# A change to a kernel

A Trainium2 kernel in Tile for eight cores. Each change is traced through the code before it is run; then its result is given, and at the end why.

## The inputs

From the reference program:

~~~python
D_MODEL = 1024
BATCH = 1
SEQ = 512
DEPTH = 2
GRID_W = 64
EPS = 1e-6
Q_BLOCK = 128
ROPE_THETA = 10000.0
NEG_INF = -1e30
N_GROUPS = 4
GROUP_WIDTH = D_MODEL // N_GROUPS
MIX_WIDTH = N_GROUPS * GROUP_WIDTH
D_FF = 256 * ((8 * D_MODEL // 3 + 255) // 256)
NA_HEAD_DIM = 64
NA_HEADS = GROUP_WIDTH // NA_HEAD_DIM
NA_KH = 8
NA_KW = 16
MLA_HEADS = 4
MLA_V = GROUP_WIDTH // MLA_HEADS
MLA_NOPE = 64
MLA_ROPE = 32
MLA_Q_RANK = D_MODEL // 4
MLA_KV_RANK = D_MODEL // 8
DIFF_HEADS = 4
DIFF_V = GROUP_WIDTH // DIFF_HEADS
DIFF_QK = DIFF_V // 2
GQA_HEADS = 4
GQA_KV_HEADS = 2
GQA_DIM = GROUP_WIDTH // GQA_HEADS
T5_BUCKETS = 32
T5_MAX_DIST = 128
A_IN = 3 * NA_HEADS * NA_HEAD_DIM
B_IN = MLA_Q_RANK + MLA_KV_RANK + MLA_ROPE
C_IN = 3 * DIFF_HEADS * DIFF_V
D_IN = (GQA_HEADS + 2 * GQA_KV_HEADS) * GQA_DIM
IN_WIDTH = A_IN + B_IN + C_IN + D_IN
IN_SPLITS = [A_IN, A_IN + B_IN, A_IN + B_IN + C_IN]
kernel_name = 'hybrid_parallel_heads_encoder'
~~~

The reference program's inputs, by name, type and shape, before any split over the cores:

~~~text
x: bfloat16 [1, 512, 1024]
ffn1_norm: bfloat16 [2, 1024]
ffn1_w_gate: bfloat16 [2, 1024, 2816]
ffn1_w_up: bfloat16 [2, 1024, 2816]
ffn1_w_down: bfloat16 [2, 2816, 1024]
mix_norm: bfloat16 [2, 1024]
w_in: bfloat16 [2, 1024, 2464]
na_q_norm: bfloat16 [2, 64]
na_k_norm: bfloat16 [2, 64]
na_rpb: bfloat16 [2, 4, 15, 31]
na_beta: bfloat16 [2, 256]
mla_q_lat_norm: bfloat16 [2, 256]
mla_w_uq: bfloat16 [2, 256, 384]
mla_kv_lat_norm: bfloat16 [2, 128]
mla_w_ukv: bfloat16 [2, 128, 512]
mla_q_norm: bfloat16 [2, 96]
mla_k_norm: bfloat16 [2, 96]
mla_beta: bfloat16 [2, 256]
diff_q_norm: bfloat16 [2, 32]
diff_k_norm: bfloat16 [2, 32]
diff_lambda: bfloat16 [2, 4, 32]
diff_subln: bfloat16 [2, 64]
gqa_q_norm: bfloat16 [2, 64]
gqa_k_norm: bfloat16 [2, 64]
gqa_beta: bfloat16 [2, 256]
w_out: bfloat16 [2, 1024, 1024]
ffn2_norm: bfloat16 [2, 1024]
ffn2_w_gate: bfloat16 [2, 1024, 2816]
ffn2_w_up: bfloat16 [2, 1024, 2816]
ffn2_w_down: bfloat16 [2, 2816, 1024]
final_norm: bfloat16 [2, 1024]
t5_bias: bfloat16 [32, 4]
~~~

## The kernel

This version passes the check below. Parts that the changes do not touch are left out, as marked.

~~~python
import math
from contextlib import ExitStack
import ml_dtypes
import numpy as np
import concourse.bass as bass
import concourse.tile as tile
from concourse import mybir
BF = mybir.dt.bfloat16
F32 = mybir.dt.float32
HF = mybir.dt.float16
AF = mybir.ActivationFunctionType
ALU = mybir.AluOpType
AX = mybir.AxisListType
GROUPS = [list(range(8))]
EPS = 1e-6
DEPTH = 2
FS = 352
FT = [(0, 128), (128, 128), (256, 96)]
OV, OL, INW = 1536, 2304, 2720
BLOCKS = [(1952, 2464, 512), (0, 512, 0), (1184, 1696, 1024), (768, 1184, OL), (512, 768, OV), (1696, 1952, OV + 256)]
# ... lines 21 to 45 left out
def _tables():
# ... lines 47 to 49 left out
    mla = np.zeros((8, 4, 32, 2, 2, 32), np.float32)
    gqa = np.zeros((8, 4, 32, 2, 2, 64), np.float32)
    inv = np.exp(-math.log(10000.0) * np.arange(0, 32, 2, dtype=np.float32) / 32).astype(np.float32)
    for r in range(8):
# ... lines 54 to 57 left out
        for qt in range(2):
# ... lines 59 to 70 left out
        ):
            mla[r, :, :, :, cs] = v.reshape(2, 32, 32).transpose(1, 0, 2)[None]
# ... lines 73 to 79 left out
    mla = np.stack([mla * np.float32(96**0.5), mla], 5)
# ... lines 81 to 83 left out
    red = [same / 256]
    for tt in range(2):
        red.append((p[:, None] % 32 == 16 * tt + p[None] % 16).astype(np.float32) / 4)
    sel = np.zeros((128, 2, 32), np.float32)
    for tt in range(2):
        sel[p, tt, 16 * tt + p % 16] = 0.5
    return dict(
        onehot=onehot, flags=flags, mask=mask, sel=sel, blk=same / 1024, red=np.stack(red, 1),
        mla=mla.reshape(8, 128, 256), gqa=gqa.reshape(8, 128, 512),
    )
def kernel(tc: tile.TileContext, ins: dict, outs: list) -> None:
# ... lines 95 to 100 left out
    c_mla = f32c("c_mla", T["mla"])
    c_gqa = f32c("c_gqa", T["gqa"])
    c_blk = f32c("c_blk", T["blk"])
    c_red = f32c("c_red", T["red"])
    c_sel = nc.inline_tensor(_bf(T["sel"]), name="c_sel")
    c_id = nc.inline_tensor(_bf(np.eye(128)), name="c_ident")
    d5 = nc.dram_tensor("d5_rows", [128 * 2048], BF)
    dna = [nc.dram_tensor(f"dna_rows{l}", [128 * 3072], BF) for l in range(DEPTH)]
    pid = nc.sync.partition_id()
    es = ExitStack()
    with es:
        W = es.enter_context(tc.sbuf_pool(name="W", bufs=1))
        K = es.enter_context(tc.sbuf_pool(name="K", bufs=1))
        wk = es.enter_context(tc.sbuf_pool(name="wk", bufs=2))
        w1 = es.enter_context(tc.sbuf_pool(name="w1", bufs=1))
        PG = es.enter_context(tc.psum_pool(name="PG", bufs=3))
        PD = es.enter_context(tc.psum_pool(name="PD", bufs=2))
        PM = es.enter_context(tc.psum_pool(name="PM", bufs=3))
        def psum(pool, shape, dt, tag):
            return pool.tile(shape, dt, name=tag, tag=tag)
        def behind(*engines):
            st = ExitStack()
            for e in engines:
                prev = next((i for i in reversed(nc.cur_bb.bb.instructions) if i.engine == e), None)
                if prev is not None:
                    st.enter_context(tc.issue_after(prev))
            return st
        PE, DVE, ACT, POOL = (
            mybir.EngineType.PE, mybir.EngineType.DVE, mybir.EngineType.Activation, mybir.EngineType.Pool,
# ... lines 130 to 132 left out
        gate = []
        def wload(dst, src, depth=2):
            i = nc.sync.dma_start(out=dst, in_=src)
            while gate:
                tc.add_manual_dep(i.ins, gate.pop().ins.name, SYNC, reason="bulk loads stay out of the exchanges' way")
            if len(inflight) >= depth:
                tc.add_manual_dep(i.ins, inflight[-depth].ins.name, SYNC, reason="bulk loads in flight")
            inflight.append(i)
        def load_ffn(l, w):
            g = W.tile([128, 8, FS], BF, name=f"wg{l}{w}", tag="wg", bufs=2)
            u = W.tile([128, 8, FS], BF, name=f"wu{l}{w}", tag="wu", bufs=2)
            d = W.tile([128, 3, 1024], BF, name=f"wd{l}{w}", tag="wd", bufs=2)
            def go():
                for t, key in ((g, f"ffn{w}_w_gate"), (u, f"ffn{w}_w_up")):
                    src = ins[key][l].rearrange("(k p) f -> p k f", k=8)
                    for j in range(2):
                        wload(t[:, 4 * j : 4 * j + 4, :], src[:, 4 * j : 4 * j + 4, :], 2 if l or w == 2 else 4)
                        if l == j == 0 and w == 1 and t is g:
# ... lines 151 to 157 stand in the diff
        def load_mix(l):
            wi = W.tile([128, 8, INW], BF, name="w_in_sb", tag="w_in_sb")
            uq = W.tile([128, 2, 384], BF, name="w_uq_sb", tag="w_uq_sb")
            ukv = W.tile([128, 512], BF, name="w_ukv_sb", tag="w_ukv_sb")
            def go(blocks, depth=2):
                src = ins["w_in"][l].rearrange("(k p) f -> p k f", k=8)
                for a, b, o in blocks:
                    for j in range(2):
                        wload(wi[:, 4 * j : 4 * j + 4, o : o + b - a], src[:, 4 * j : 4 * j + 4, a:b], depth)
                        for _ in range(3):
                            next(early, None)
            def go_dup():
                two = lambda o: wi[:, :, o : o + 128].rearrange("p k (i x) -> p k i x", i=2)
                one = lambda o: wi[:, :, o : o + 64].unsqueeze(2).to_broadcast([128, 8, 2, 64])
# ... lines 172 to 178 left out
            def go_out(depth=2):
                wo = M[1] = W.tile([128, 8, 1024], BF, name="w_out_sb", tag="w_out_sb")
# ... lines 181 to 185 left out
            M = [wi, None, uq, ukv, go, go_up, go_out, go_dup]
            return M
        ld = lambda dst, src: nc.sync.dma_start(out=dst, in_=src)
        xb = wk.tile([128, 2, 256], BF, name="xb", tag="xg0", bufs=1)
# ... lines 190 to 194 left out
        ident = K.tile([128, 128], BF, name="ident")
        blk = K.tile([128, 128], F32, name="blk")
        ld(blk[:], c_blk[:])
        grow = K.tile([16, 128], BF, name="grow")
        F = {}
        F[0, 1] = load_ffn(0, 1)
        F[0, 1][3]()
# ... lines 202 to 210 stand in the diff
        nc.vector.memset(mh[:], -0.5)
        sel = K.tile([128, 2, 32], BF, name="sel")
        wm = K.tile([128, 2], BF, name="wm")
        for i, v in enumerate((1 / 256, 1 / 128)):
            nc.vector.memset(wm[:, i : i + 1], v)
        cE = K.tile([128, 5], F32, name="cE")
        for i, v in enumerate((64 * EPS, 32 * EPS, 96 * EPS, 1.0, EPS)):
            nc.vector.memset(cE[:, i : i + 1], v)
        G2 = w1.tile([64, 128], BF, name="grow2")
        nc.vector.memset(G2[:], 1.0)
# ... lines 221 to 226 stand in the diff
        rg = w1.tile([128, 2, 2, 2, 64], F32, name="rg", tag="rg")
        gm = w1.tile([128, 2, 2, DEPTH, 32], BF, name="gm")
        gg = w1.tile([128, 2, 2, DEPTH, 64], BF, name="gg")
        rp = w1.tile([128, DEPTH, 465], BF, name="rp")
        lp = w1.tile([128, DEPTH, 4, 32], BF, name="lp")
        gf = K.tile([128, DEPTH, 256], BF, name="gf")
        def early_loads():
            ld(sel[:], c_sel[:])
            ld(t5[:], ins["t5_bias"][:, :])
# ... lines 236 to 243 left out
            yield ld(
                G2[48:56, 0:64], ins["diff_subln"][:, :].unsqueeze(1).to_broadcast([2, 4, 64])
            )
            yield g2(48, 8, 64, 64, ins["gqa_beta"].rearrange("l (h d) -> (l h) d", d=64))
            for i, qk in enumerate("qk"):
                yield g2(56 + 2 * i, 2, 0, 64, ins[f"na_{qk}_norm"][:, :])
                yield ld(
                    G2[56 + 2 * i : 58 + 2 * i, 64:128].rearrange("l (m f) -> l m f", m=2),
                    ins[f"diff_{qk}_norm"][:, :].unsqueeze(1).to_broadcast([2, 2, 32]),
                )
                yield g2(60 + 2 * i, 2, 0, 64, ins[f"mla_{qk}_norm"][:, 0:64])
            for i, qk in enumerate("qk"):
                yield ld(gm[:, 0, i], ins[f"mla_{qk}_norm"][:, 64:96].unsqueeze(0).to_broadcast([128, DEPTH, 32]))
                yield ld(gg[:, 0, i], ins[f"gqa_{qk}_norm"][:, :].unsqueeze(0).to_broadcast([128, DEPTH, 64]))
        early = early_loads()
        def rope_loads():
            ld(rm[:], c_mla[bass.ds(pid, 1), :, :].rearrange("o p (h s i f) -> (o p) h s i f", h=2, s=2, i=2))
            ld(rg[:], c_gqa[bass.ds(pid, 1), :, :].rearrange("o p (h s i f) -> (o p) h s i f", h=2, s=2, i=2))
# ... lines 262 to 266 left out
        def bias_loads():
            ld(fl[:], c_flags[bass.ds(pid, 1), :, :].rearrange("o b x -> (o b) x"))
            ld(oh[:], c_oh[bass.ds(pid, 1), :, :].rearrange("o b x -> (o b) x"))
            ld(rp[:], ins["na_rpb"].rearrange("l o a b -> o l (a b)").to_broadcast([128, DEPTH, 465]))
        def late_loads():
            ld(mk[:], c_mask[bass.ds(pid, 1), :, :, :].rearrange("o p q c -> (o p) q c"))
            ld(lp[:], ins["diff_lambda"][:, :, :].unsqueeze(0).to_broadcast([128, DEPTH, 4, 32]))
            for c in range(4):
                ld(
                    gf[32 * c : 32 * c + 32],
                    ins["final_norm"][:, 256 * c : 256 * c + 256].unsqueeze(0).to_broadcast([32, DEPTH, 256]),
                )
        def gc(name, l):
            o, n = {"ffn1": (8 * l, 8), "mix": (16 + 8 * l, 8), "ffn2": (32 + 8 * l, 8), "lat": (48 + 3 * l, 3),
                    "y0": (56 + 4 * l, 4), "y1": (64 + 4 * l, 4)}[name]
            return gcol[:, o : o + n]
        gx = K.tile([128, DEPTH, 2], F32, name="gx")
        nlam = K.tile([128, DEPTH], F32, name="nlam")
        B5 = K.tile([128, 2, 512], BF, name="B5")
        BN = [K.tile([128, 2, 512], BF, name=f"BN{l}") for l in range(DEPTH)]
        MTa = K.tile([128, DEPTH, 2, 2, 2, 32], HF, name="MT")
        GTa = K.tile([128, DEPTH, 2, 2, 2, 64], HF, name="GT")
        MT = [MTa[:, l] for l in range(DEPTH)]
        GT = [GTa[:, l] for l in range(DEPTH)]
        sT = [K.tile([128, 8, 96], HF, name=f"sT{h}") for h in range(2)]
        sM = K.tile([96, 8, 2, 48], HF, name="sM")
        pads = [w1.tile([128, 15, 128], BF, name=f"pad{l}", tag=f"pad{l}") for l in range(DEPTH)]
        frow = w1.tile([128, 1024], BF, name="frow", tag="frow")
# ... lines 295 to 299 left out
        def setup_pads(l):
            if True:
                rv = rp[:, l, :].rearrange("p (a b) -> p a b", a=15)
                nc.vector.tensor_scalar(pads[l][:, :, 48:79], rv, fl[:, 0:1], None, op0=ALU.mult)
# ... lines 304 to 311 stand in the diff
                nc.scalar.copy(frow[:, 512 * j : 512 * j + 512], fp[:])
        def scratch_write(l):
            ld(
                bass.AP(tensor=dna[l], offset=0, ap=[[16 * 3072 + 128, 8], [3073, 16], [1, 1920]]),
# ... lines 316 to 319 left out
        raws = {}
        def scratch_read(l):
            raws[l] = w1.tile([128, 2, 512], BF, name=f"rawN{l}", tag=f"pad{l}")
            for qt in range(2):
                ld(
                    raws[l][:, qt].rearrange("p (r c) -> p r c", r=8),
                    bass.AP(tensor=dna[l], offset=7 * 128 + 63 - 32 * qt, ap=[[3072, 128], [128, 8], [1, 64]]),
                )
            if l == 0:
                raws["5"] = w1.tile([128, 2, 512], BF, name="raw5", tag="frow")
                ld(raws["5"][:], bass.AP(tensor=d5, offset=511, ap=[[2048, 128], [-32, 2], [1, 512]]))
        def setup_gains():
            gps = psum(PM, [128, 64], BF, "m")
            nc.tensor.transpose(gps[:], G2[:], ident[0:64, 0:64])
            nc.vector.tensor_copy(gcol[:, 16:80], gps[:])
            for i, r, p0, p1, s in (
                (0, 56, 0, 64, 8.0), (0, 56, 64, 128, 32**0.5), (1, 60, 0, 64, 96**0.5), (1, 60, 64, 128, 1.0),
            ):
                nc.vector.scalar_tensor_tensor(
                    gx[p0:p1, :, i], gcol[p0:p1, 16 + r : 18 + r], s, gcol[p0:p1, 18 + r : 20 + r], op0=ALU.mult, op1=ALU.mult
                )
            for l in range(DEPTH):
                y1 = gc("y1", l)[0:64]
                nc.vector.tensor_scalar(y1, y1, 0.2 + 0.6 * math.exp(-0.3 * l), None, op0=ALU.mult)
        def setup_ropes():
            for i in range(2):
                for cs in range(2):
                    for tab, gn, rt, w in ((MTa, gm, rm, 32), (GTa, gg, rg, 64)):
                        nc.vector.tensor_tensor(
                            tab[:, :, :, cs, i, :], rt[:, :, cs, i, :].unsqueeze(1).to_broadcast([128, DEPTH, 2, w]),
                            gn[:, cs, i].unsqueeze(2).to_broadcast([128, DEPTH, 2, w]), op=ALU.mult,
# ... lines 351 to 355 left out
        def setup_na(l):
            for qt in range(2):
                for hf in range(2):
                    mv = mk[:, qt, 32 * hf : 32 * hf + 32].rearrange("p (t a) -> p t a", t=2)
                    nc.vector.tensor_tensor(
                        in_order(BN[l], qt, hf), keys(raws[l], qt, hf), mv.unsqueeze(2).to_broadcast([128, 2, 8, 16]), op=ALU.add
                    )
        def setup_b5():
            for qt in range(2):
                for hf in range(2):
                    nc.scalar.copy(in_order(B5, qt, hf), keys(raws["5"], qt, hf))
        def setup_lam():
            pr = w1.tile([128, DEPTH, 2, 32], F32, name="lpr")
            lv = lp[:].rearrange("p l (i j) f -> p l i j f", j=2)
            nc.vector.tensor_tensor(pr[:], lv[:, :, :, 0, :], lv[:, :, :, 1, :], op=ALU.mult)
            ls = w1.tile([128, DEPTH, 2], F32, name="ls")
            nc.vector.tensor_reduce(ls[:], pr[:], axis=AX.X, op=ALU.add)
            le = w1.tile([128, DEPTH, 2], F32, name="le")
            nc.scalar.activation(le[:], ls[:], AF.Exp)
            for l in range(DEPTH):
                li = 0.8 - 0.6 * math.exp(-0.3 * l)
                nc.vector.scalar_tensor_tensor(
                    nlam[:, l : l + 1], le[:, l, 1:2], -li, le[:, l, 0:1], op0=ALU.add, op1=ALU.subtract
# ... lines 379 to 381 left out
        def rsqrt_act(dst, src, n):
            t = wk.tile([128, n], F32, name="lnv", tag=f"lnv{n}")
            nc.scalar.activation(t[:], src, AF.Ln)
            nc.scalar.activation(dst, t[:], AF.Exp, scale=-0.5)
        def act_set(name):
            tc.keep_in_program_order(nc.scalar.preload_act_table_set(name))
        def warm(n):
            wp = psum(PM, [128, 128], F32, "m")
            for _ in range(n):
                nc.tensor.matmul(wp[:], idh[:], idh[:], start=True, stop=True)
        nst, r1, c1 = {}, {}, {}
        def n_sq(h, x=None, col=0, gain=None):
            x = xr[h][:] if x is None else x
            ss = wk.tile([128, 2], F32, name="ss", tag=f"ss{h}")
            sq = wk.tile([128, 256], F32, name="sq", tag="sq")
            nc.scalar.activation(sq[:], x, AF.Square, accum_out=ss[:, 0:1])
            nst[h] = dict(ss=ss, x=x)
            if gain is not None:
                xg = wk.tile([128, 256], F32, name="xg", tag=f"xg{h}", bufs=1)
                nc.vector.tensor_tensor(xg[:], x, gain, op=ALU.mult)
                sg = wk.tile([128, 256], F32, name="sgx", tag="sq")
                nc.scalar.activation(sg[:], xg[:], AF.Square, accum_out=ss[:, 1:2])
                nst[h]["xg"] = xg
        def n_mm(h, n=1):
            mp = psum(PM, [128, 2], F32, "m")
            nc.tensor.matmul(mp[:, 0:n], blk[:], nst[h]["ss"][:, 0:n], start=True, stop=True)
            return mp
        def n_ss(h):
            xg = nst[h].get("xg")
            mp = n_mm(h, 1 if xg is None else 2)
            v = wk.tile([128, 4], F32, name="v", tag="v")
            r = wk.tile([128, 2], F32, name="r", tag=f"r{h}")
            nc.vector.tensor_scalar(v[:, 0:1], mp[:, 0:1], EPS, None, op0=ALU.add)
            if xg is None:
                rsqrt(r[:, 0:1], v[:, 0:1], 1)
                nst[h]["r"] = r[:, 0:1]
            else:
                nc.vector.reciprocal(v[:, 2:3], v[:, 0:1])
                nc.vector.tensor_scalar(v[:, 1:2], mp[:, 1:2], v[:, 2:3], EPS, op0=ALU.mult, op1=ALU.add)
                rsqrt(r[:], v[:, 0:2], 2)
# ... lines 422 to 427 stand in the diff
            xs = wk.tile([128, 256], HF, name="xs", tag="xs")
            nc.vector.tensor_scalar(xs[:], x, r, None, op0=ALU.mult)
            nst[h]["xs"] = xs
        def n_tp(h, gains, out):
            tp = psum(PM, [128, 2, 128], HF, "m")
            for j in range(2):
                nc.tensor.transpose(tp[:, j, :], nst[h]["xs"][:, 128 * j : 128 * j + 128], idh[:])
            nc.vector.tensor_tensor(
                out.rearrange("p (c j) t -> p c j t", j=2), tp[:].rearrange("p j (c t) -> p c j t", c=4),
                gains.rearrange("p (c j) -> p c j", j=2).unsqueeze(3).to_broadcast([128, 4, 2, 32]), op=ALU.mult,
            )
        def n_keep(h):
            st = nst[h]
            if "xg" in st:
                nc.vector.tensor_scalar(xr[h][:], st["xg"][:], st["rf"], None, op0=ALU.mult)
            a = st["r1"] if "r1" in st else st["r"]
            k = wk.tile([128, 9], F32, name="r1k", tag=f"r1k{h}")
            nc.vector.tensor_copy(k[:, 0:1], a)
            nc.vector.tensor_tensor(k[:, 1:2], a, a, op=ALU.mult)
            nc.vector.tensor_scalar(k[:, 4:9], cE[:], k[:, 1:2], None, op0=ALU.mult)
            r1[h], c1[h] = k[:, 0:1], k[:, 4:9]
        xr = [K.tile([128, 256], F32, name=f"xres{h}") for h in range(2)]
# ... lines 450 to 453 left out
        def alltoall(pairs, stream):
            with tc.collective(replica_groups=GROUPS, shared_outs=[p[0] for p in pairs], sems=len(pairs), stream=stream) as cc:
                for i, (d, s, pat) in enumerate(pairs):
                    n = cc.remote_dma_broadcast_einops(d, s, remote_sem=cc.sems[i], rearrange=pat)
                    cc.wait_inc(cc.sems[i], n, acquire=[d])
        ROWS = "R (S a) f -> S (R a) f"
        COLS = "R p S f -> S p R f"
        ags, acts, recvs, mark = {}, {}, {}, {}
        def ffn_ag(l, w, h):
            hT = wk.tile([128, 8, 32], HF, name=f"hT{h}", tag=f"hT{h}")
            n_xs(h)
            n_tp(h, gc(f"ffn{w}", l), hT[:])
            ag = wk.tile([128, 8, 8, 32], HF, name=f"ag{h}", tag=f"ag{h}", bufs=1)
# ... lines 467 to 473 stand in the diff
            act = wk.tile([128, 3, 256], HF, name=f"act{h}", tag=f"act{h}", bufs=1)
            for f, (f0, M) in enumerate(FT):
                pg = psum(PG, [128, 2, 256], F32, "g")
                for gi, wt in enumerate((wg, wu)):
                    for k in range(8):
                        mm = nc.tensor.matmul(pg[0:M, gi, :], wt[:, k, f0 : f0 + M], agv[:, k], start=k == 0, stop=k == 7)
                        if f == gi == k == 0:
                            mark["gu", h] = mm
# ... lines 482 to 485 left out
                nc.vector.tensor_tensor(act[0:M, f, :], sg[0:M], pg[0:M, 1, :], op=ALU.mult)
# ... lines 487 to 489 left out
        def ffn_dn(l, w, h, after={}):
            wd, act = F[l, w][2], acts[h]
            recv = wk.tile([128, 2, 1024], HF, name=f"recv{h}", tag=f"recv{h}", bufs=1)
            pairs = []
            snds = [wk.tile([128, 1024], HF, name="snd", tag="snd", bufs=3) for _ in range(2)]
# ... lines 495 to 501 stand in the diff
                        pds[tt, dh][:], act[0:M, f, 128 * tt : 128 * tt + 128], wd[0:M, f, 512 * dh : 512 * dh + 512],
                        start=f == 0, stop=f == 2,
                    )
            def ev(tt, dh):
                if dh == 0:
                    nc.scalar.activation(snds[tt][:, 0:512], pds[tt, dh][:], AF.Copy)
                else:
                    nc.vector.tensor_copy(snds[tt][:, 512:1024], pds[tt, dh][:])
                    pairs.append((recv[:, tt, :], snds[tt][:], ROWS))
            mm(0, 0, (0, 1))
            mm(0, 1, (0, 1))
            for tt in range(2):
                for dh in range(2):
                    mm(tt, dh, (2,) if tt == 0 else (0, 1, 2))
                    ev(tt, dh)
                    if (tt, dh) in after:
                        after[tt, dh]()
            alltoall(pairs, f"s{h}")
            recvs[h] = recv
        def ffn_red(h, gain=None):
            pr = psum(PM, [128, 256], F32, "m")
            for tt in range(2):
                for c in range(4):
                    nc.tensor.matmul(
                        pr[32 * c : 32 * c + 32, :], sel[:, tt, :], recvs[h][:, tt, 256 * c : 256 * c + 256],
                        start=tt == 0, stop=tt == 1,
                    )
            mark["red"] = nc.vector.tensor_tensor(xr[h][:], xr[h][:], pr[:], op=ALU.add)
            n_sq(h, gain=gain)
        mx, rx, sh = [{}, {}], {}, {}
# ... lines 532 to 540 left out
        def mc_eps(h):
            mp = n_mm(h)
# ... lines 543 to 549 left out
            nc.vector.scalar_tensor_tensor(
                ev, mp[:, 0:1].to_broadcast([128, 5]), EPS, c1[h], op0=ALU.add, op1=ALU.mult
# ... lines 552 to 554 left out
        def mc_epsV(h):
            ev = mx[h]["ev"]
            mp = psum(PM, [128, 2, 2], F32, "m")
            for tt in range(2):
                nc.tensor.matmul(mp[:, tt, :], red[:, 1 + tt, :], ev[:, 3:5], start=True, stop=True)
            mx[h]["eV"] = mp
        def mc_av(h):
            mp = mx[h]["eV"]
            av = sh["av"][:, h]
            nc.vector.tensor_copy(
                av[:, 2:10].rearrange("p (t i) -> p t i", t=2)[:, :, 0:3], mp[:, :, 0:1].to_broadcast([128, 2, 3])
            )
            nc.vector.tensor_copy(av[:, 10:12], mp[:, :, 1])
# ... lines 568 to 572 left out
        def mc_qk(l, h, M):
            wi, hT = M[0], mx[h]["hT"]
            Q = psum(PG, [128, 384], F32, "g")
# ... lines 576 to 580 left out
        def mc_lat(l, h, M):
            wi, hT = M[0], mx[h]["hT"]
            L = psum(PM, [128, 4, 32], F32, "m")
# ... lines 584 to 587 left out
        def mc_latc(l, h):
# ... lines 589 to 592 left out
            nc.scalar.copy(krd[:], L[0:32, 3, :].unsqueeze(1).to_broadcast([32, 4, 32]))
            mx[h].update(lat=lat, krd=krd)
        dup = lambda t: t.rearrange("p (t a) -> p t a", t=2).unsqueeze(2).to_broadcast([128, 2, 2, 16])
# ... lines 596 to 633 left out
        def mc_sq(h):
            Q, ev = mx[h]["Q"], mx[h]["ev"]
            sq = wk.tile([128, 384], F32, name="sqm", tag="sqm", bufs=1)
# ... lines 637 to 647 left out
        def mc_rr(h):
            rr = wk.tile([128, 12], F32, name="rr", tag="rr")
            rsqrt_act(rr[:], mx[h]["vv"][:], 12)
            mx[h]["rr"] = rr
        def mc_nn(h):
            nn = wk.tile([128, 12, 32], HF, name="nn", tag="nn")
            nc.vector.tensor_tensor(
                nn[:], mx[h]["Q"][:].rearrange("p (g d) -> p g d", d=32),
                mx[h]["rr"][:].unsqueeze(2).to_broadcast([128, 12, 32]), op=ALU.mult,
            )
            mx[h]["nn"] = nn
        def mc_g(l, h):
# ... lines 660 to 665 left out
            nc.vector.tensor_tensor(g1[:], ng.rearrange("p (i a) f -> p i (a f)", i=2), GT[l][:, h, 0], op=ALU.mult)
            for z in range(2):
                nc.vector.tensor_tensor(g2z[:, :, z, :], ngz[:, :, 1 - z, :], gsz[:, :, z, :], op=ALU.mult)
            nc.vector.tensor_tensor(g1[:], g1[:], g2[:], op=ALU.add)
# ... lines 670 to 672 left out
        def mc_Tn(l, h):
            s4 = sT[h][:].rearrange("p (h e) f -> p h e f", e=2)
            fl_n = mx[h]["nn"][:].rearrange("p g d -> p (g d)")
            tn = psum(PM, [128, 2, 128], HF, "m")
# ... lines 677 to 679 left out
            nc.scalar.copy(s4[:, :, :, 0:32], hv(tn[:, 1, :]).unsqueeze(2).to_broadcast([128, 4, 2, 32]))
            nc.scalar.activation(s4[:, :, :, 32:48], he(tn[:, 0, :]), AF.Copy, scale=gx[:, l, 0:1])
        def mc_Tg(l, h):
            s4 = sT[h][:].rearrange("p (h e) f -> p h e f", e=2)
            tg = psum(PM, [64, 2, 128], HF, "m")
            for i in range(2):
                nc.tensor.transpose(tg[:, i, :], mx[h]["g1"][:, i, :], idh[:])
            nc.vector.tensor_copy(s4[0:64, :, :, 48:80], hv(tg[:, 1, :]).unsqueeze(2).to_broadcast([64, 4, 2, 32]))
            mark["send"] = nc.vector.tensor_copy(s4[0:64, :, :, 80:96], he(tg[:, 0, :]))
            rT = wk.tile([128, 8, 96], HF, name=f"rT{h}", tag=f"rT{h}", bufs=1)
            alltoall([(rT[:], sT[h][:], COLS)], f"s{h}")
            rx[h] = [rT, None, None]
        def mc_smm(h):
            l2, l2D = mx[h]["l2"], mx[h]["l2D"]
            mp = psum(PM, [128, 4], F32, "m")
            rows = lambda o: (lambda c: mp[32 * c : 32 * c + 32, o : o + 1])
            for tt in range(2):
                proj(rows(2 + tt), lambda k: l2D[:, tt].rearrange("p e a -> p (e a)"), lambda k, c: wm[:, 1:2], 1)
            proj(rows(1), lambda k: l2[:, 2, :], lambda k, c: wm[:, 1:2], 1)
            proj(rows(0), lambda k: l2[:, k, :], lambda k, c: wm[:, 0:1], 2)
            mx[h]["mp"] = mp
        def mc_av2(h):
            mp, av, ev = (mx[h][k] for k in ("mp", "av", "ev"))
            nc.vector.tensor_scalar(av[:, 0:2], mp[:, 0:2], ev[:, 4:5], None, op0=ALU.add)
            nc.vector.tensor_tensor(
                av[:, 2:10].rearrange("p (t i) -> p t i", t=2)[:, :, 3], mp[:, 2:4], av[:, 10:12], op=ALU.add
            )
        def mc_rl(h):
            rl = sh["rl"][:, h]
            rsqrt_act(rl, mx[h]["av"][:, 0:10], 10)
            mx[h]["rl"] = rl
        def mc_sendV(l, h):
            V, rl = mx[h]["V"], mx[h]["rl"]
            sV = wk.tile([128, 2, 4, 64], HF, name="sV", tag="sV")
            nc.vector.tensor_tensor(
                sV[:].rearrange("p t g d -> p (t g) d"), V[:].rearrange("p t g d -> p (t g) d"),
                rl[:, 2:10].unsqueeze(2).to_broadcast([128, 8, 64]), op=ALU.mult,
            )
            rV = wk.tile([128, 512], HF, name=f"rV{h}", tag=f"rV{h}", bufs=1)
            alltoall([(rV[:], sV[:].rearrange("p t g d -> p (t g d)"), ROWS)], f"v{h}")
            rx[h][2] = rV
        def mc_zc(h):
            nc.scalar.activation(sh["zs"][:, h], mx[h]["Z"][:], AF.Copy)
        def mc_zq(h):
            zs, sz = sh["zs"][:, h], sh["sz"][:, h]
            s2 = wk.tile([128, 192], F32, name="sqz", tag="sqz", bufs=1)
            for i, (a, b) in enumerate(((0, 96), (96, 160), (160, 192))):
                nc.scalar.activation(s2[:, a:b], zs[:, a:b], AF.Square, accum_out=sz[:, i : i + 1])
        def mc_mla1(l):
            sz, rl, av, ev = (sh[k] for k in ("sz", "rl", "av", "ev"))
            q = wk.tile([128, 2, 5], F32, name="szq", tag="szq")
            nc.vector.tensor_tensor(q[:, :, 0], rl[:, :, 1], sz[:, :, 3], op=ALU.mult)
            nc.vector.scalar_tensor_tensor(q[:, :, 2], ev[:, :, 3], 96 * EPS, sz[:, :, 2], op0=ALU.mult, op1=ALU.add)
            nc.vector.scalar_tensor_tensor(q[:, :, 3], av[:, :, 0], 96 * EPS, sz[:, :, 0], op0=ALU.mult, op1=ALU.add)
            nc.vector.tensor_tensor(q[:, :, 1], q[:, :, 0], q[:, :, 0], op=ALU.mult)
            nc.vector.tensor_tensor(q[:, :, 1], q[:, :, 1], sz[:, :, 1], op=ALU.mult)
            nc.vector.tensor_tensor(q[:, :, 4], q[:, :, 1], q[:, :, 2], op=ALU.add)
            t = wk.tile([128, 2, 2], F32, name="lnz", tag="lnz")
            rz = wk.tile([128, 2, 2], F32, name="rz", tag="rz")
            nc.scalar.activation(t[:], q[:, :, 3:5], AF.Ln)
            nc.scalar.activation(rz[:], t[:], AF.Exp, scale=-0.5)
            sh.update(q=q, rz=rz)
# ... lines 742 to 762 stand in the diff
            tm = psum(PM, [96, 2, 2, 128], HF, "m")
            for h in range(2):
                for i in range(2):
                    nc.tensor.transpose(tm[:, h, i, :], mq[:, h, i, :], idh[:])
            m5 = sM[:].rearrange("p (c e) h f -> p c e h f", e=2)
            for h in range(2):
                nc.scalar.copy(m5[:, :, :, h, 0:32], hv(tm[:, h, 1, :]).unsqueeze(2).to_broadcast([96, 4, 2, 32]))
                nc.scalar.activation(m5[:, :, :, h, 32:48], he(tm[:, h, 0, :]), AF.Copy, scale=gx[0:96, l, 1:2])
            rM = wk.tile([96, 8, 2, 48], HF, name="rM", tag="rM", bufs=1)
            alltoall([(rM[:].rearrange("p R h f -> p R (h f)"), sM[:].rearrange("p S h f -> p S (h f)"), COLS)], "m0")
# ... lines 773 to 775 left out
            Q[qt]["m"] = qcopy(96, sh["rM"][:, :, qt, 32:48], "q_m")
        def attention(l):
            (TA, _, _), (TB, _, _) = rx[0], rx[1]
            def qcopy(p1, src, nm, eng=nc.gpsimd):
# ... lines 780 to 786 stand in the diff
            for qt, eng in ((0, nc.vector), (1, nc.gpsimd)):
                Q[qt]["n"] = qcopy(128, rx[qt][0][:, :, 32:48], "q_nd", eng)
                Q[qt]["g"] = qcopy(64, rx[qt][0][0:64, :, 80:96], "q_g", eng)
            maps = [
                ("na", 0, 64, "n", (TA, TB), 0, BN[l], 0, 0),
                ("d0", 64, 96, "n", (TA, TB), 0, B5, 2, 1),
                ("d1", 96, 128, "n", (TA, TB), 0, B5, 2, 1),
# ... lines 794 to 800 stand in the diff
                    dict(
                        yp=psum(PD, [128, 4, 64], F32, "d"), E={}, PT={},
                        ls=wk.tile([128, 8], F32, name="lsum", tag="lsum"),
                        nm=wk.tile([128, 8], F32, name="nmax", tag="nmax"),
# ... lines 805 to 807 left out
            def scores(qt, i):
                nme, p0, p1, q, ks, kc, bias, g, vc = maps[i]
                t = state[qt]
                if nme == "ml":
                    ks = [sh["rM"][:, :, hf] for hf in range(2)]
                q = Q[qt][q]
                S = psum(PG, [128, 512], F32, "g")
                if bias is not None:
                    nc.tensor.matmul(S[:], ident[:], bias[:, qt, :], start=True, stop=False)
                for hf in range(2):
                    kT = ks[hf][p0:p1, :, kc : kc + 32].rearrange("p R (t a) -> p t R a", t=2)
                    nc.tensor.matmul(S[:, 256 * hf : 256 * hf + 256], q[p0:p1, :], kT, start=bias is None, stop=bias is None or hf == 1)
                nc.vector.tensor_reduce(t["nm"][:, i : i + 1], S[:], axis=AX.X, op=ALU.max, negate=True)
# ... lines 821 to 827 stand in the diff
                        rho[:, 1:2], t["ls"][:, 1:2], nlam[:, l : l + 1], rho[:, 0:1], op0=ALU.mult, op1=ALU.mult
                    )
                    dg = wk.tile([128, 128], HF, name="dg", tag="dg")
                    nc.vector.tensor_scalar(dg[:], idh[:], rho[:, 1:2], None, op0=ALU.mult)
                    t["dg"] = dg
            def transp(qt, i):
                nme = maps[i][0]
                t = state[qt]
                if nme == "d0":
                    return
                if nme == "d1":
                    tp = psum(PM, [128, 4, 128], F32, "m")
                    for kt in range(4):
                        nc.tensor.matmul(tp[:, kt, :], t["E"]["d0"][:, 128 * kt : 128 * kt + 128], idh[:], start=True, stop=False)
                        nc.tensor.matmul(tp[:, kt, :], t["E"]["d1"][:, 128 * kt : 128 * kt + 128], t["dg"][:], start=False, stop=True)
                else:
                    tp = psum(PM, [128, 4, 128], HF, "m")
# ... lines 845 to 851 stand in the diff
                t["PT"][i] = PT
            def pv(qt, i):
                g, vc = maps[i][7:9]
                t = state[qt]
                if i not in t["PT"]:
                    return
                for kt in range(4):
                    o = 256 * (kt % 2) + 64 * vc
                    nc.tensor.matmul(
                        t["yp"][:, g, :], t["PT"][i][:, kt, :], rx[kt // 2][2][:, o : o + 64], start=kt == 0, stop=kt == 3
                    )
# ... lines 863 to 895 stand in the diff
            tp = psum(PM, [128, 2, 128], HF, "m")
            for gp in range(2):
                nc.tensor.transpose(tp[:, gp, :], yn[:, 2 * gp : 2 * gp + 2, :].rearrange("p g d -> p (g d)"), idh[:])
            yT = wk.tile([128, 2, 4, 32], HF, name="yT", tag="yT")
            for gp in range(2):
                nc.vector.tensor_tensor(
                    yT[:, gp], hv(tp[:, gp, :]), gc(f"y{gp}", l).unsqueeze(2).to_broadcast([128, 4, 32]), op=ALU.mult
                )
            ym[qt] = yT
        def out_p(l, h, M, after={}):
            wo, yT = M[1], ym[h]
            po = psum(PM, [128, 256], F32, "m")
            for k in range(8):
                for c in range(4):
                    nc.tensor.matmul(
                        po[32 * c : 32 * c + 32, :], yT[:, k // 4, k % 4, :], wo[:, k, 256 * c : 256 * c + 256],
                        start=k == 0, stop=k == 7,
                    )
                if k in after:
                    after[k]()
            nc.vector.tensor_tensor(xr[h][:], xr[h][:], po[:], op=ALU.add)
            n_sq(h)
        def final(l, h):
            o = wk.tile([128, 256], BF, name="of", tag="of")
            nc.vector.scalar_tensor_tensor(o[:], xr[h][:], nst[h]["r"], gf[:, l, :], op0=ALU.mult, op1=ALU.mult)
            og = wk.tile([128, 8, 256], BF, name="og", tag=f"ag{h}", bufs=1)
# ... lines 922 to 925 left out
        es.enter_context(tc.manual_schedule(engines={PE, mybir.EngineType.SP}))
        LNEXP, SILU = "natural_log_exp_and_others", "silu_and_others"
        M = load_mix(0)
        for h in range(2):
# ... lines 930 to 935 stand in the diff
        warm(24)
        for h in range(2):
            nc.vector.tensor_copy(xr[h][:], xb[:, h, :])
        with behind(POOL):
            setup_zero()
        bias_loads()
        M[4](BLOCKS, 3)
        ld(red[:], c_red[:])
        rope_loads()
        M[5]()
        for l in range(DEPTH):
            if l == 0:
                ffn_gu(l, 1, 0)
            else:
                with behind(DVE):
# ... lines 951 to 959 stand in the diff
                        setup_gains()
                        setup_swaps()
                    with behind(DVE):
                        setup_pads(0)
            ffn_gu(l, 1, 1, {(2, 0): lambda: (mc_eps(0), setup_early()), (1, 0): lambda: (ffn_red(0), mc_xs(0)), (2, 1): lambda: mc_x(l, 0)})
            def setup_bias():
                if l == 0:
                    with behind(ACT, DVE):
# ... lines 968 to 974 left out
            with tc.manual_schedule(engines={DVE, ACT, POOL}):
# ... lines 976 to 1008 left out
                mc_vup(l, 0, M)
                mc_v(l, 1, M, 0)
                mc_Tn(l, 1)
# ... lines 1012 to 1017 stand in the diff
                mc_epsV(1)
                mc_smm(1)
                mc_lT(l, 1)
# ... lines 1021 to 1026 left out
                mc_vup(l, 1, M)
                mc_sendV(l, 1)
                mc_up(l, 1, M)
                mc_zc(1)
# ... lines 1031 to 1039 stand in the diff
                for qt in range(2):
                    queries_m(qt)
            if l == 0:
                gate.append(mark["red"])
                M[6](1)
                F[0, 2] = load_ffn(0, 2)
                gate.append(mark["mla"])
                F[0, 2][3]()
                with behind(DVE):
                    setup_pads(1)
                scratch_write(1)
                scratch_read(1)
# ... lines 1052 to 1080 stand in the diff
                n_ss(1)
                final(l, 1)
~~~

## The check

Each version is built for the chip and then run in the instruction-level simulator with its race detector on. The run must end, and the outputs must be finite and agree with the reference within bounds. A version can fail by a data race, a semaphore race, a deadlock, NaN or inf, wrong values, a read of memory that it has not written, or a refusal by the build. The simulator fills memory that was never written with NaN and refuses most reads of bytes that still belong to an earlier tile. Tile gives a tile its slot at its first write; tiles of one tag take their slots in the order in which the code first writes them, while other ready work may be reordered; a deadlock over slots is found when the kernel is built. The race detector takes semaphore waits and drains, with what follows from them, as order. Queue order serves between TensorE's matmuls and transposes, except in the row-tile case below; on another engine it does not order a compute instruction's write after an earlier compute instruction's read, whatever the distance. It also counts as data races, when nothing orders them, two engines on one PSUM bank and 32-partition quadrant, reads included; two matmuls from different row tiles of one tiling mode into one bank and quadrant; and two Pool instructions in which different Q7 cores both read or both write the same 16 partitions, the cores being counted from each operand's start partition. A wait on an engine's compute instruction covers its earlier compute instructions. Most reads of SBUF or PSUM bytes last written under another tensor's name are refused, padding included.

## Change 1, to the kernel above

~~~diff
--- before.py
+++ after.py
@@ -151,7 +151,7 @@
                             ld(ident[:], c_id[:])
                             ld(grow[:], ins["ffn1_norm"].rearrange("l (k p) -> (l k) p", p=128))
                 src = ins[f"ffn{w}_w_down"][l]
-                dep = 2 if l or w == 2 else 3
+                dep = 2 if l or w == 2 else 1
                 wload(d[:, 0:2, :], src[0:256, :].rearrange("(f p) d -> p f d", f=2), dep)
                 wload(d[0:96, 2, :], src[256:352, :], dep)
             return g, u, d, go
@@ -202,9 +202,6 @@
         idh = K.tile([128, 128], HF, name="idh")
         nc.vector.tensor_copy(idh[:], ident[:])
         gcol = K.tile([128, 80], F32, name="gcol")
-        gps = psum(PM, [128, 16], BF, "m")
-        nc.tensor.transpose(gps[:], grow[:], ident[0:16, 0:16])
-        nc.vector.tensor_copy(gcol[:, 0:16], gps[:])
         half = K.tile([128, 2], F32, name="half")
         nc.vector.memset(half[:], 0.5)
         mh = K.tile([128, 32], F32, name="mh")
@@ -221,6 +218,7 @@
         fl = K.tile([128, 2], F32, name="fl")
         mk = K.tile([128, 2, 64], BF, name="mk")
         red = K.tile([128, 3, 128], F32, name="red")
+        redb = K.tile([128, 128], BF, name="redb")
         oh = w1.tile([32, 1024], BF, name="oh", tag="oh")
         t5 = w1.tile([32, 1], BF, name="t5")
         rm = w1.tile([128, 2, 2, 2, 32], F32, name="rm")
@@ -304,8 +302,7 @@
                 lo = pads[l][:, :, 64:95]
                 nc.vector.scalar_tensor_tensor(lo, rv, fl[:, 1:2], lo, op0=ALU.mult, op1=ALU.add)
         def setup_t5():
-            t5r = w1.tile([32, 128], BF, name="t5r")
-            nc.vector.tensor_copy(t5r[:], t5[:].to_broadcast([32, 128]))
+            t5r = raws["t5r"]
             for j in range(2):
                 fp = psum(PM, [128, 512], F32, "m")
                 nc.tensor.matmul(fp[:], t5r[:], oh[:, 512 * j : 512 * j + 512], start=True, stop=True)
@@ -422,6 +419,13 @@
                 rc = wk.tile([128, 1], F32, name="rc", tag=f"rc{h}")
                 nc.vector.tensor_tensor(rc[:], r[:, 0:1], r[:, 1:2], op=ALU.mult)
                 nst[h].update(x=xg[:], r=rc[:], rf=r[:, 0:1], r1=r[:, 1:2])
+        def n_ss_act(h):
+            mp = n_mm(h)
+            lv = wk.tile([128, 1], F32, name="lnv", tag="lnv1")
+            nc.scalar.activation(lv[:], mp[:, 0:1], AF.Ln, bias=cE[:, 4:5])
+            r = wk.tile([128, 1], F32, name="r", tag=f"ra{h}")
+            nc.scalar.activation(r[:], lv[:], AF.Exp, scale=-0.5)
+            nst[h]["r"] = r[:]
         def n_xs(h, x=None, r=None):
             x = nst[h]["x"] if x is None else x
             r = nst[h]["r"] if r is None else r
@@ -467,7 +471,8 @@
             allgather(ag[:], hT[:], "R p k t -> S p R k t", f"s{h}")
             ags[h] = ag
             if w == 1:
-                n_keep(h)
+                with behind(DVE):
+                    n_keep(h)
         def ffn_gu(l, w, h, after={}):
             wg, wu, wd, _ = F[l, w]
             agv = ags[h][:].rearrange("p R k (t a) -> p k t R a", t=2)
@@ -495,7 +500,7 @@
             pds = {}
             def mm(tt, dh, fs):
                 if (tt, dh) not in pds:
-                    pds[tt, dh] = psum(PD, [128, 512], F32, "d")
+                    pds[tt, dh] = psum(PG, [128, 512], F32, "g") if (tt, dh) == (1, 0) else psum(PD, [128, 512], F32, "d")
                 for f in fs:
                     M = FT[f][1]
                     nc.tensor.matmul(
@@ -742,21 +747,21 @@
         def mc_mla2(l):
             zs, q, rz = (sh[k] for k in ("zs", "q", "rz"))
             rk = wk.tile([128, 2], F32, name="rk", tag="rk")
-            nc.vector.tensor_tensor(rk[:], rz[:, :, 1], q[:, :, 0], op=ALU.mult)
+            nc.gpsimd.tensor_tensor(rk[:], rz[:, :, 1], q[:, :, 0], op=ALU.mult)
             mq = wk.tile([128, 2, 2, 96], HF, name="mq", tag="mq", bufs=1)
             for i, a, b, o, r in ((1, 160, 192, 64, rz[:, :, 1]), (0, 0, 96, 0, rz[:, :, 0]), (1, 96, 160, 0, rk[:])):
-                nc.vector.tensor_tensor(
+                nc.gpsimd.tensor_tensor(
                     mq[:, :, i, o : o + b - a], zs[:, :, a:b], r.unsqueeze(2).to_broadcast([128, 2, b - a]), op=ALU.mult
                 )
             m1 = wk.tile([128, 2, 2, 32], HF, name="m1", tag="m1")
             m2 = wk.tile([128, 2, 2, 32], HF, name="m2", tag="m2")
-            nc.vector.tensor_tensor(m1[:], mq[:, :, :, 64:96], MT[l][:, :, 0], op=ALU.mult)
+            nc.gpsimd.tensor_tensor(m1[:], mq[:, :, :, 64:96], MT[l][:, :, 0], op=ALU.mult)
             for z in range(2):
-                nc.vector.tensor_tensor(
+                nc.gpsimd.tensor_tensor(
                     m2[:, :, :, 16 * z : 16 * z + 16], mq[:, :, :, 80 - 16 * z : 96 - 16 * z],
                     MT[l][:, :, 1, :, 16 * z : 16 * z + 16], op=ALU.mult,
                 )
-            mark["mla"] = nc.vector.tensor_tensor(mq[:, :, :, 64:96], m1[:], m2[:], op=ALU.add)
+            mark["mla"] = nc.gpsimd.tensor_tensor(mq[:, :, :, 64:96], m1[:], m2[:], op=ALU.add)
             sh["mq"] = mq
         def mc_sendM(l):
             mq = sh["mq"]
@@ -780,7 +785,7 @@
                 q = wk.tile([128, 8, 16], HF, name=nm, tag=nm)
                 eng.tensor_copy(q[0:p1], src)
                 return q[:].rearrange("p R a -> p (R a)")
-            yR = w1.tile([128, 2, 4, 64], HF, name="yR")
+            yR = w1.tile([128, 2, 260], HF, name="yR")
             rx[0].append(yR)
             Q = [{}, {}]
             sh["Q"] = Q, qcopy
@@ -794,7 +799,7 @@
                 ("gq", 0, 64, "g", (TA, TB), 48, None, 3, 2),
                 ("ml", 0, 96, "m", None, 0, None, 1, 3),
             ]
-            yS = w1.tile([128, 2, 256], HF, name="yS", tag="rg")
+            yS = w1.tile([128, 2, 260], HF, name="yS", tag="rg")
             state = []
             for qt in range(2):
                 state.append(
@@ -821,7 +826,9 @@
                 Em = wk.tile([128, 512], HF, name="E", tag="E", bufs=5)
                 nc.scalar.activation(Em[:], S[:], AF.Exp, bias=t["nm"][:, i : i + 1], accum_out=t["ls"][:, i : i + 1])
                 t["E"][nme] = Em
-                if nme == "d1":
+            def weights(qt, i):
+                if maps[i][0] == "d1":
+                    t = state[qt]
                     rho = wk.tile([128, 2], F32, name="rho", tag="rho")
                     nc.vector.reciprocal(rho[:, 0:1], t["ls"][:, 2:3])
                     nc.vector.scalar_tensor_tensor(
@@ -845,7 +852,7 @@
                     for kt in range(4):
                         nc.tensor.transpose(tp[:, kt, :], t["E"][nme][:, 128 * kt : 128 * kt + 128], idh[:])
                 PT = wk.tile([128, 4, 128], HF, name="PT", tag="PT", bufs=3)
-                if nme in ("na", "gq"):
+                if nme == "na":
                     nc.vector.tensor_copy(PT[:], tp[:])
                 else:
                     nc.scalar.copy(PT[:], tp[:])
@@ -863,33 +870,35 @@
                 j = 1 if maps[i][0] == "d1" else i
                 nc.vector.reciprocal(t["il"][:, j : j + 1], t["ls"][:, j : j + 1])
                 nc.vector.tensor_scalar(yS[:, qt, 64 * g : 64 * g + 64], t["yp"][:, g, :], t["il"][:, j : j + 1], None, op0=ALU.mult)
+                sq = wk.tile([128, 64], F32, name="ysq", tag="ysq")
+                yg = yS[:, qt, 64 * g : 64 * g + 64]
+                nc.vector.scalar_tensor_tensor(
+                    sq[:], yg, 1.0, yg, op0=ALU.mult, op1=ALU.mult, accum_out=sums(yS, qt)[:, g : g + 1]
+                )
                 if i == 4:
-                    alltoall([(yR[:, qt].rearrange("p g d -> p (g d)"), yS[:, qt, :], ROWS)], f"s{qt}")
-            seq = [(0, 0), (0, 1), (0, 2), (0, 3), (1, 0), (0, 4), (1, 1), (1, 2), (1, 3), (1, 4)]
+                    alltoall([(yR[:, qt, :], yS[:, qt, :], ROWS)], f"s{qt}")
+            seq = [(0, 0), (0, 1), (0, 2), (0, 3), (1, 1), (1, 2), (0, 4), (1, 0), (1, 3), (1, 4)]
             for n in range(len(seq) + 3):
                 yield n
-                for lag, fn in ((0, scores), (2, transp), (3, pv)):
+                for lag, fn in ((2, transp), (0, scores), (1, weights), (3, pv)):
                     if 0 <= n - lag < len(seq):
                         fn(*seq[n - lag])
+                warm(4)
         ym = {}
-        def out_ss(qt):
+        def sums(t, qt):
+            return t[:, qt, 256:260].bitcast(BF)
+        def out_r(qt):
             yR = rx[0][3]
-            ysq = wk.tile([128, 4, 64], F32, name="ysq", tag="sq")
-            nc.scalar.activation(ysq[:], yR[:, qt], AF.Square)
-            yss = wk.tile([128, 4], F32, name="yss", tag="yss")
-            nc.vector.tensor_reduce(yss[:], ysq[:], axis=AX.X, op=ALU.add)
-            ym[qt] = yss
-        def out_r(qt):
-            yss = ym[qt]
+            yss = sums(yR, qt)
             mp = psum(PM, [128, 4], F32, "m")
-            nc.tensor.matmul(mp[:], red[:, 0, :], yss[:], start=True, stop=True)
-            m = wk.tile([128, 4], F32, name="ym", tag="ym")
-            nc.vector.tensor_scalar(m[:], mp[:], EPS, None, op0=ALU.add)
-            nc.vector.tensor_scalar(m[:, 2:3], yss[:, 2:3], 1.0 / 64, EPS, op0=ALU.mult, op1=ALU.add)
+            nc.tensor.matmul(mp[:], redb[:], yss, start=True, stop=True)
+            lv = wk.tile([128, 4], F32, name="lnv", tag="lnv4")
+            nc.scalar.activation(lv[:], mp[:], AF.Ln, bias=cE[:, 4:5])
+            nc.scalar.activation(lv[:, 2:3], yss[:, 2:3], AF.Ln, bias=cE[:, 4:5], scale=1.0 / 64)
             yr = wk.tile([128, 4], F32, name="yr", tag="yr")
-            rsqrt_act(yr[:], m[:], 4)
+            nc.scalar.activation(yr[:], lv[:], AF.Exp, scale=-0.5)
             yn = wk.tile([128, 4, 64], HF, name="yn", tag="yn")
-            nc.vector.tensor_tensor(yn[:], rx[0][3][:, qt], yr[:].unsqueeze(2).to_broadcast([128, 4, 64]), op=ALU.mult)
+            nc.vector.tensor_tensor(yn[:], yR[:, qt, 0:256].rearrange("p (g d) -> p g d", g=4), yr[:].unsqueeze(2).to_broadcast([128, 4, 64]), op=ALU.mult)
             ym[qt] = yn
         def out_t(l, qt):
             yn = ym[qt]
@@ -930,6 +939,9 @@
             n_sq(h, x=xb[:, h, :])
         for h in range(2):
             n_ss(h)
+        gps = psum(PM, [128, 16], BF, "m")
+        nc.tensor.transpose(gps[:], grow[:], ident[0:16, 0:16])
+        nc.vector.tensor_copy(gcol[:, 0:16], gps[:])
         warm(6)
         for h in range(2):
             ffn_ag(0, 1, h)
@@ -951,9 +963,17 @@
                     setup_na(1)
                 gl = gf[:, l - 1, :]
                 ffn_gu(l, 1, 0, {(1, 0): lambda: ffn_red(1, gl), (1, 1): lambda: n_ss(1), (2, 1): lambda: ffn_ag(l, 1, 1)})
+            if l:
+                gate.append(mark["gu", 0])
+                M[6](1)
+                F[1, 2] = load_ffn(1, 2)
+                F[1, 2][3]()
             ffn_dn(l, 1, 0)
             def setup_early():
                 with behind(DVE):
+                    if l == 0:
+                        raws["t5r"] = t5r = w1.tile([32, 128], BF, name="t5r")
+                        nc.vector.tensor_copy(t5r[:], t5[:].to_broadcast([32, 128]))
                     M[7]()
                 if l == 0:
                     with behind(DVE, ACT, POOL):
@@ -1012,6 +1032,7 @@
                 mc_g(l, 1)
                 mc_Tg(l, 1)
                 if l == 0:
+                    nc.gpsimd.tensor_copy(redb[:], red[:, 0, :])
                     setup_b5()
                     setup_na(0)
                     setup_lam()
@@ -1031,9 +1052,10 @@
                 att = attention(l)
                 next(att)
                 mc_zq(1)
+                next(att)
                 mc_mla1(l)
+                mc_mla2(l)
                 next(att)
-                mc_mla2(l)
                 next(att)
                 next(att)
                 mc_sendM(l)
@@ -1052,29 +1074,29 @@
                 F[1, 1] = load_ffn(1, 1)
                 F[1, 1][3]()
                 M2 = load_mix(1)
-                M2[4](BLOCKS)
+                M2[4](BLOCKS, 1)
                 M2[5]()
             for n in att:
-                if n == 11:
-                    out_ss(0)
+                pass
+            warm(10)
             out_r(0)
+            warm(8)
             out_t(l, 0)
-            out_ss(1)
+            warm(2)
             out_p(l, 0, M, {3: lambda: out_r(1)})
+            n_ss_act(0)
             out_t(l, 1)
             act_set(SILU)
-            out_p(l, 1, M, {1: lambda: n_ss(0), 5: lambda: ffn_ag(l, 2, 0)})
+            out_p(l, 1, M, {2: lambda: ffn_ag(l, 2, 0)})
+            warm(20)
             ffn_gu(l, 2, 0, {(0, 1): lambda: n_ss(1), (1, 0): lambda: ffn_ag(l, 2, 1)})
             last = l + 1 == DEPTH
             if not last:
                 M = M2
-                M[6]()
             ffn_dn(l, 2, 0)
             ffn_gu(l, 2, 1, {(1, 0): lambda: ffn_red(0, None if last else gf[:, l, :]), (2, 0): lambda: n_ss(0)})
             if not last:
                 ffn_dn(l, 2, 1, {(0, 0): lambda: ffn_ag(l + 1, 1, 0)})
-                F[1, 2] = load_ffn(1, 2)
-                F[1, 2][3]()
             else:
                 ffn_dn(l, 2, 1, {(0, 0): lambda: final(l, 0)})
                 ffn_red(1)
~~~

### Trace

1. The hunks, in order:
   - The `w_down` load depth for the first FFN goes from 3 to 1.
   - The `gcol[:, 0:16]` transpose moves to after the first `n_ss`.
   - New tile `redb` (BF [128,128]).
   - `t5r` is created in `setup_early` and handed over through `raws`.
   - New `n_ss_act` (tags `lnv1`, `ra{h}`).
   - `n_keep` runs under `behind(DVE)`.
   - `pds[1,0]` comes from PG tag `g`.
   - `mc_mla2` goes to Pool.
   - `yR` and `yS` become [128,2,260].
   - `weights` is split from `scores`, and the `gq` PT copy goes to ACT.
   - Squares are summed on the sender into `sums(yS, qt)`. The sequence is reordered and `warm(4)` is added.
   - `out_ss` is removed and `out_r` rewritten.
   - The loads of `M[6]` and `F[1,2]` move into layer 1.
   - `redb` is filled, the attention steps shift, `warm` calls are added, and `n_ss` becomes `n_ss_act` for h=0.

2. Load depth 1: `len(inflight) >= 1` gives `inflight[-1]`, an earlier DMA. The edge points backwards, so there is no cycle.

3. Is `gcol[:, 0:16]` read before its new write? Its first reader is `n_tp` in `ffn_ag(0, 1, h)`, printed after the moved copy. The `n_ss` calls in front read `blk` and `ss` only. `grow` and `ident` are loaded in `F[0, 1][3]()`, earlier. This closes.

4. `raws["t5r"]`: could `setup_t5` run before the key exists? `setup_early` runs from the `(2, 0)` callback of `ffn_gu(l, 1, 1)`. The printed body of `setup_early` holds no `setup_t5`, and `setup_bias` is defined after that call. The calling line is left out. `t5` is loaded at the first step of `early`, which `M[4](BLOCKS, 3)` advances. Nothing printed reads the key too soon.

5. `n_ss_act`: `cE[:, 4:5]` holds `EPS`, the fifth value of the tuple. `blk` already carries 1/1024, so Ln(mp+EPS) followed by Exp(-0.5·) is the reciprocal root. It follows `out_p(l, 0)`, whose `n_sq(0)` sets `ss` and `x`, and precedes `ffn_ag(l, 2, 0)`, which reads `nst[0]["r"]`. Under w=2 `n_keep` is not called, so the [128,1] `r` suffices. Ln and Exp stand before `act_set(SILU)` in the code.

6. `behind(DVE)` around `n_keep` ties its instructions to a preceding DVE instruction; every edge points backwards.

7. PSUM slots in `ffn_dn`: (0,0) and (0,1) take the two `d` slots, (1,0) takes a `g` slot, and (1,1) waits for a `d` slot. `ev(0,0)` frees one, and its matmuls (f=2) stand earlier on PE. The `g` slot needs an earlier `pg` freed by its activation and multiply. [128,512] F32 is 2 KiB, one bank. There is no cycle.

8. `mc_mla2` on Pool: the Trainium skill's PSUM page says GpSimd cannot touch PSUM. `rz`, `q`, `rk`, `mq`, `m1`, `m2`, `MT` are SBUF tiles, and `zs` is a copy taken out of PSUM by `mc_zc`. All operands start at partition 0 over 128 partitions, so Q7 core k stays on its own 16. The query copies start at 0 as well. `mark["mla"]` becomes a Pool instruction, which the gated load can wait on as before. `mc_sendM` transposes `mq` later, through a tracked dependency.

9. Attention trips. The sequence is (0,0),(0,1),(0,2),(0,3),(1,1),(1,2),(0,4),(1,0),(1,3),(1,4).
   - n=0: `scores(0,0)`.
   - n=3: `scores(0,3)`, `weights(0,2)` making `dg`, `pv(0,0)`.
   - n=4: `transp(0,2)` reads `E["d0"]`, `E["d1"]` and `dg`, all made.
   - n=6: `scores(0,4)` needs `Q[0]["m"]`.
   - n=12: `pv(1,4)` ends the loop.

   The five `next(att)` calls before `mc_sendM` run n=0 to 3, and `queries_m` follows, so n=6 finds its query. `pv` at n=3 needs `rx[..][2]`, set by `mc_sendV`, earlier.

10. Slots in that loop: E has 5. E1 is last read at n=4 and its slot is retaken by E6 at n=6; E4 is read at n=7 and retaken at n=9. PT has 3 with a lifetime of one step. `warm(4)` takes one PM slot after `pv`, written by PE alone and released at its last matmul; three slots rotate without a tile held across the step. In `out_p`, `po` is held while one more PM tile (`mp` or `tp`) is used, two of three.

11. Are all 260 columns of `yS` written before sending? The groups written are g=0 (`na`), 2 (`d1`), 3 (`gq`), 1 (`ml`); `d0` returns early in `pv`. Each writes 64 columns and one sum column. `alltoall` runs at i=4, and (0,4) and (1,4) each come after the other maps of their qt. Columns 256:260 bitcast to BF are four 2-byte elements of the same tile. `yS` needs 1040 bytes per partition, `rg` 2048, so the shared tag holds it.

12. `out_r`: `redb` and `yss` are both BF, and 1/256 is exact in BF. `redb` is filled from `red[:, 0, :]` in layer 0 before `out_r`, and `red` was loaded earlier. Column 2 is overwritten by Ln(yss/64+EPS), the old formula. The sums lose precision to bf16, at most about 0.4 % each and half that after the root.

13. Is `accum_out` into BF legal? The scalar_tensor_tensor output `sq` is F32 and the accumulator goes to SBUF. The Trainium skill's page on scalar operands and accumulators names int32 as the rejected accumulator type, not bf16. Whether the builder's low-precision check covers `accum_out`, or lines 95 to 100 permit it, is not printed. Both inputs of the multiply are the same slice, so their quadrants agree.

14. Layer 1 loads: `M` is `M2` by then. `mark["gu", 0]` was set by the `ffn_gu` just issued, whose inputs do not need the gated loads. The `w_out_sb` slot is released by `out_p(0, 1)`, and F[1,2] reuses F[0,2]'s slot, last read in layer 0's `ffn_dn`. SP waits only on earlier work.

15. Space: the new tiles add well under 2 KiB per partition; the total cannot be formed from the printed lines.

16. The riskiest new access is the BF accumulator inside the HF tile, sent as raw bytes. The write at every g before `if i == 4` closes its coverage, while the builder's view of the dtype stays the residual doubt. No ordering, slot or value fault was followed to a failure, so the forecast is a pass, with a build refusal as the next most likely end.

Verdict before the run: it passes the check (chance of passing: 70 in 100).

### Result

The version passed the check.

## Why change 1 passed

A near version produced NaN or inf:

~~~text
concourse.bass_interp.WorkerFailure: Worker process crashed during simulation: 1 (exit code 1), 2 (exit code 1), 3 (exit code 1), 4 (exit code 1), 5 (exit code 1), 6 (exit code 1), 7 (exit code 1), 8 (exit code 1)
Worker 1 raised bass_rust.NonfiniteError: yS_1125 has 1 nan elements, 0.023674242424242424%
(The other workers' errors are in this exception's `raised`, and on stderr.)
~~~

From that version to this one (the hunks that bear on the fault; 3 others are left out):

~~~diff
--- before.py
+++ after.py
@@ -785,5 +786,5 @@
                 eng.tensor_copy(q[0:p1], src)
                 return q[:].rearrange("p R a -> p (R a)")
-            yR = w1.tile([128, 2, 264], HF, name="yR")
+            yR = w1.tile([128, 2, 260], HF, name="yR")
             rx[0].append(yR)
             Q = [{}, {}]
@@ -799,5 +800,5 @@
                 ("ml", 0, 96, "m", None, 0, None, 1, 3),
             ]
-            yS = w1.tile([128, 2, 264], HF, name="yS", tag="rg")
+            yS = w1.tile([128, 2, 260], HF, name="yS", tag="rg")
             state = []
             for qt in range(2):
@@ -871,5 +872,8 @@
                 nc.vector.tensor_scalar(yS[:, qt, 64 * g : 64 * g + 64], t["yp"][:, g, :], t["il"][:, j : j + 1], None, op0=ALU.mult)
                 sq = wk.tile([128, 64], F32, name="ysq", tag="ysq")
-                nc.scalar.activation(sq[:], yS[:, qt, 64 * g : 64 * g + 64], AF.Square, accum_out=sums(yS, qt)[:, g : g + 1])
+                yg = yS[:, qt, 64 * g : 64 * g + 64]
+                nc.vector.scalar_tensor_tensor(
+                    sq[:], yg, 1.0, yg, op0=ALU.mult, op1=ALU.mult, accum_out=sums(yS, qt)[:, g : g + 1]
+                )
                 if i == 4:
                     alltoall([(yR[:, qt, :], yS[:, qt, :], ROWS)], f"s{qt}")
@@ -883,10 +887,10 @@
         ym = {}
         def sums(t, qt):
-            return t[:, qt, 256:264].bitcast(F32)
+            return t[:, qt, 256:260].bitcast(BF)
         def out_r(qt):
             yR = rx[0][3]
             yss = sums(yR, qt)
             mp = psum(PM, [128, 4], F32, "m")
-            nc.tensor.matmul(mp[:], red[:, 0, :], yss, start=True, stop=True)
+            nc.tensor.matmul(mp[:], redb[:], yss, start=True, stop=True)
             lv = wk.tile([128, 4], F32, name="lnv", tag="lnv4")
             nc.scalar.activation(lv[:], mp[:], AF.Ln, bias=cE[:, 4:5])
~~~

The riskiest place is the four sums of squares that travel inside the fp16 tile `yS`. `alltoall([(yR[:, qt, :], yS[:, qt, :], ROWS)], f"s{qt}")` sends the whole row as fp16, so the sum columns must also be finite when their bits are read as fp16.

The near version used `256:264` with `.bitcast(F32)`. Each fp32 sum filled two fp16 elements, and its low half is arbitrary mantissa bits. Whenever five of them, in the fp16 exponent position, are all ones, the checker reads NaN or inf.

Its message names `yS_1125`, with 1 NaN at 0.023674 %, which is 1 in 4224. 4224 is 16 × 264, likely the 16-row slice going to one receiver. The checker judges a sent operand in the dtype of the view through which it is read, here fp16 because `yS[:, qt, :]` is sent without a bitcast; the message's count fits rows of 264 fp16 elements, and the message does not state the dtype.

Here `t[:, qt, 256:260].bitcast(BF)` makes each sum a single 2-byte element. Its top five exponent bits are all ones only when the bf16 exponent field is at least 248, a value of 2^121 or more. A sum of 64 squares of fp16 values stays below about 2^38, so no finite sum reads as non-finite. The VectorE accumulator writes all four columns, one per g, before the send at `i == 4`, and `out_r` reads them back under the same bitcast.

On a chip. No chip run of this version is shown, and a pass in the simulator leaves that open.

The trace in hindsight. Step 16 picked the right access, "the BF accumulator inside the HF tile, sent as raw bytes", and step 11 showed all 260 columns written. Neither asked how the sum's bits read as fp16, which is the fault of the near version; coverage alone would have cleared that version too.

Step 3 is false in "read `blk` and `ss` only": `n_ss` also reads `mp` and `v`, though not `gcol` in its printed lines.

The pass settles step 13's doubt for this instruction: the build takes the BF `accum_out` of this scalar_tensor_tensor. Step 4 rested on the left-out call of `setup_t5`, and step 15 on a total that cannot be formed; this run met no failure in either.

To carry over. When values of another dtype are packed into a tile that is then sent under the tile's own dtype, check that every bit pattern those values can take is also finite as that dtype: here fp32 halves in an fp16 tile were not, bf16 sums were.
